# A change to a kernel

A Trainium2 kernel in Tile for eight cores. Each change is traced through the code before it is run; then its result is given, and at the end why.

## The inputs

From the reference program:

~~~python
D_MODEL = 1024
BATCH = 1
SEQ = 256
DEPTH = 1
MOBA_HEAD_DIM = 64
MOBA_HEADS = (D_MODEL // 2) // MOBA_HEAD_DIM
MOBA_WIDTH = MOBA_HEADS * MOBA_HEAD_DIM
MOBA_BLOCK = 256
MOBA_TOPK = 3
Q_BLOCK = 128
GLA_HEADS = 4
GLA_VAL_DIM = (D_MODEL // 2) // GLA_HEADS
GLA_KEY_DIM = GLA_VAL_DIM // 2
GLA_VWIDTH = GLA_HEADS * GLA_VAL_DIM
GLA_KWIDTH = GLA_HEADS * GLA_KEY_DIM
GLA_GATE_RANK = 16
GLA_GATE_TAU = 16.0
GLA_CHUNK = 64
MIX_WIDTH = MOBA_WIDTH + GLA_VWIDTH
IN_COLS = 3 * MOBA_WIDTH + 2 * GLA_KWIDTH + 2 * GLA_VWIDTH + GLA_GATE_RANK
D_FF = 256 * ((8 * D_MODEL // 3 + 255) // 256)
CONV_WIDTH = 3
ROPE_THETA = 10000.0
EPS = 1e-6
kernel_name = "hymba_moba_gla_convglu"
_drawn_inputs = setup_float32
def setup_float32(seed: int = 0) -> dict:
    key = jax.random.key(0)
    ks = jax.random.split(key, 16)
    f32 = jnp.float32
    D, L = D_MODEL, DEPTH
    nrm = lambda k, shape, fan: jax.random.normal(k, shape, f32) * (fan ** -0.5)
    return {
        "x": jax.random.normal(ks[0], (BATCH, SEQ, D), f32),
        "attn_norm_g": 1.0 + 0.02 * jax.random.normal(ks[1], (L, D), f32),
        "w_in": nrm(ks[2], (L, D, IN_COLS), D),
        "w_gate_up": nrm(ks[3], (L, GLA_GATE_RANK, GLA_KWIDTH), GLA_GATE_RANK),
        "b_gate": 0.1 * jax.random.normal(ks[4], (L, GLA_KWIDTH), f32),
        "gla_norm_g": 1.0 + 0.02 * jax.random.normal(ks[5], (L, GLA_HEADS, GLA_VAL_DIM), f32),
        "w_out": nrm(ks[6], (L, MIX_WIDTH, D), MIX_WIDTH),
        "ffn_norm_g": 1.0 + 0.02 * jax.random.normal(ks[7], (L, D), f32),
        "w_ffn_up": nrm(ks[8], (L, D, 2 * D_FF), D),
        "conv_w": nrm(ks[9], (L, CONV_WIDTH, 2 * D_FF), CONV_WIDTH),
        "conv_b": 0.02 * jax.random.normal(ks[10], (L, 2 * D_FF), f32),
        "w_ffn_down": nrm(ks[11], (L, D_FF, D), D_FF),
        "final_norm_g": 1.0 + 0.02 * jax.random.normal(ks[12], (D,), f32),
    }
def setup_float32(seed=0):
    import zlib
    import numpy as np
    out = dict(_drawn_inputs(seed))
    spreads = {}
    factors = {'attn_norm_g': 2.83,
     'b_gate': 3.184,
     'gla_norm_g': 6.462,
     'ffn_norm_g': 4.105,
     'conv_b': 4.192,
     'final_norm_g': 2.892}
    for name, (base, spread) in spreads.items():
        noise = np.random.default_rng([zlib.crc32(name.encode()), seed]).standard_normal(out[name].shape)
        drawn = base * np.exp(spread * noise) if base else spread * noise
        out[name] = __import__('jax').numpy.asarray(drawn.astype(out[name].dtype))
    for name, factor in factors.items():
        out[name] = (out[name] * factor).astype(out[name].dtype)
    return out
def setup_inputs():
    return {k: jnp.asarray(v).astype(jnp.bfloat16) for k, v in setup_float32(0).items()}
~~~

## The kernel

This version passes the check below.

~~~python
import contextlib
import numpy as np
import ml_dtypes
import concourse.bass as bass
from concourse import mybir
BF = mybir.dt.bfloat16
F32 = mybir.dt.float32
AF = mybir.ActivationFunctionType
OP = mybir.AluOpType
AX = mybir.AxisListType
RG = [list(range(8))]
S = 256
EPS = 1e-6
FT = [(0, 128), (128, 128), (256, 96)]
def input_shard_spec():
    ax = ("core_a", "core_b", "hbm")
    return {"w_out": (None, None, ax), "w_ffn_down": (None, ax, None)}
def _consts():
    bf = ml_dtypes.bfloat16
    p = np.arange(128)[:, None]
    pos = np.arange(S, dtype=np.float64)[None, :]
    ang = pos / (10000.0 ** ((p % 32) / 32.0))
    sel = [(4 * (p % 16) + q == np.arange(64)[None, :]).astype(np.float32) for q in range(4)]
    j = np.arange(64)[None, :]
    sel += [((p % 16 == j // 4) & (p // 16 == 2 * (j % 4) + c)).astype(np.float32) for c in range(2)]
    k = np.arange(64)
    blk = np.where(k[:, None] // 4 == k[None, :] // 4, 1.0 / 1024, 0.0).astype(np.float32)
    blk = np.concatenate([blk, np.zeros_like(blk)])
    return (np.concatenate([np.cos(ang), np.sin(ang)], 1).astype(bf),
            np.concatenate(sel, 1).astype(bf), blk)
def kernel(tc, ins, outs):
    nc = tc.nc
    dcs_np, sel_np, blk_np = _consts()
    dcs_d = nc.inline_tensor(dcs_np, name="c_dcs")
    sel_d = nc.inline_tensor(sel_np, name="c_sel")
    blk_d = nc.inline_tensor(blk_np, name="c_blk")
    pe, ve, ac, gp, sy = nc.tensor, nc.vector, nc.scalar, nc.gpsimd, nc.sync
    w_in = ins["w_in"][0].rearrange("(k p) c -> p k c", p=128)
    x_d = ins["x"][0]
    ET = mybir.EngineType
    with tc.sbuf_pool(name="sb", bufs=1) as P, tc.psum_pool(name="ps", bufs=1) as Q, \
            tc.manual_schedule(engines={ET.PE, ET.Activation, ET.DVE, ET.SP, ET.Pool}), contextlib.ExitStack() as stack:
        def sb(shape, dt, name):
            return P.tile(shape, dt, name=name)
        def ps(shape, dt, name, bank):
            return Q.tile(shape, dt, name=name, tag=f"b{bank}")
        xin = [sb([128, 1024], BF, f"x{i}") for i in range(2)]
        prm = sb([8, 128], BF, "prm")
        dcs = sb([128, 512], BF, "dcs")
        wA = sb([128, 8, 16], BF, "wA")
        wB = sb([128, 8, 2, 64], BF, "wB")
        wD = sb([128, 8, 2, 64], BF, "wD")
        wC = sb([128, 8, 4, 64], BF, "wC")
        gup = sb([128, 64], BF, "gup")
        bB = sb([128, 64], BF, "bB")
        gB = sb([128, 64], BF, "gB")
        sy.dma_start(out=xin[0][:], in_=x_d[0:128, :])
        pid = sy.partition_id()
        gpid = gp.partition_id()
        o64 = pid * 64
        hh = pid // 2
        oth = (hh * 4 + 1 - pid) * 64
        ac.dma_start(out=prm[:], in_=ins["attn_norm_g"][0].rearrange("(k p) -> k p", p=128))
        ac.dma_start(out=xin[1][:], in_=x_d[128:256, :])
        ac.preload_act_table_set("natural_log_exp_and_others")
        sy.dma_start(out=wA[:], in_=w_in[:, :, 3072:3088])
        sy.dma_start(out=wB[:, :, 0, :], in_=w_in[:, :, bass.ds(hh * 64 + 1536, 64)])
        sy.dma_start(out=gup[:], in_=ins["w_gate_up"][0][:, bass.ds(hh * 64, 64)].unsqueeze(0).to_broadcast([8, 16, 64]))
        sy.dma_start(out=wB[:, :, 1, :], in_=w_in[:, :, bass.ds(hh * 64 + 1792, 64)])
        sy.dma_start(out=bB[:], in_=ins["b_gate"][0, bass.ds(hh * 64, 64)].partition_broadcast(128))
        sy.dma_start(out=wD[:, :, 1, :], in_=w_in[:, :, bass.ds(o64 + 512, 64)])
        sy.dma_start(out=dcs[:], in_=dcs_d[:])
        sy.dma_start(out=wD[:, :, 0, :], in_=w_in[:, :, bass.ds(o64, 64)])
        sy.dma_start(out=wC[:, :, 0, :], in_=w_in[:, :, bass.ds(o64 + 2560, 64)])
        sy.dma_start(out=wC[:, :, 1, :], in_=w_in[:, :, bass.ds(o64 + 2048, 64)])
        sy.dma_start(out=wC[:, :, 2, :], in_=w_in[:, :, bass.ds(oth + 2048, 64)])
        sy.dma_start(out=wC[:, :, 3, :], in_=w_in[:, :, bass.ds(o64 + 1024, 64)])
        gcol = sb([128, 1], BF, "gcol")
        sy.dma_start(out=gB[:], in_=ins["gla_norm_g"].rearrange("o h d -> o (h d)")[0, bass.ds(o64, 64)].partition_broadcast(128))
        wO = sb([128, 8, 128], BF, "wO")
        wo_d = ins["w_out"][0].rearrange("(s r q) d -> s q r d", s=2, q=64)
        for s in range(2):
            sy.dma_start(out=wO[s * 64:(s + 1) * 64], in_=wo_d[s])
        sy.dma_start(out=gcol[:], in_=ins["ffn_norm_g"].rearrange("o d -> d o")[bass.ds(pid * 128, 128), :])
        cvr = sb([8, 352], BF, "cvr")
        sy.dma_start(out=cvr[0:6, :], in_=ins["conv_w"][0].rearrange("j (h c) -> (j h) c", h=2)[:, bass.ds(pid * 352, 352)])
        sy.dma_start(out=cvr[6:8, :], in_=ins["conv_b"].rearrange("o (h c) -> (o h) c", h=2)[:, bass.ds(pid * 352, 352)])
        wU = [sb([128, 4, 2, 352], BF, f"wU{k}") for k in range(2)]
        wu_d = ins["w_ffn_up"][0].rearrange("(k p) (h c) -> p k h c", p=128, h=2)
        def load_up(k, h, c0, c1):
            sy.dma_start(out=wU[k][:, :, h, c0:c1], in_=wu_d[:, k * 4:k * 4 + 4, h, bass.ds(pid * 352 + c0, c1 - c0)])
        for k in range(2):
            for h in range(2):
                load_up(k, h, 0, 256)
        load_up(0, 0, 256, 352)
        wF = sb([128, 3, 1024], BF, "wF")
        wf_d = ins["w_ffn_down"][0]
        sel = sb([128, 384], BF, "sel")
        blk = sb([128, 64], F32, "blk")
        fs = [sb([128, 1], F32, f"fs{a}") for a in range(2)]
        for f in fs:
            gp.memset(f[:], 0.0)
        fg = sb([64, 256], BF, "fg")
        one = sb([128, 128], BF, "one")
        ve.memset(one[:], 1.0)
        wrm = sb([128, 512], BF, "wrm")
        ve.memset(wrm[:], 0.0)
        eps = sb([128, 1], F32, "eps")
        ve.memset(eps[:], EPS)
        inv1k = sb([128, 1], BF, "inv1k")
        ve.memset(inv1k[:], 1.0 / 1024)
        m4 = sb([128, 4], F32, "m4")
        bd = sb([128, 4, 64], BF, "bd")
        wAT = sb([128, 128], BF, "wAT")
        wG = sb([128, 8, 64], BF, "wG")
        irs = sb([128, 2], F32, "irs")
        dr = sb([128, 2, 128], BF, "dr")
        q2 = sb([128, 256], BF, "q2")
        kr = sb([128, 256], BF, "kr")
        qh = sb([128, 4, 2, 32], BF, "qh")
        for t in (q2[64:128, :], kr[64:128, :], qh[0:64, :, 1, :], qh[64:128, :, 0, :]):
            ve.memset(t, 0.0)
        c18 = sb([128, 192], BF, "c18")
        ve.memset(c18[:], 0.125)
        ident = sb([128, 128], BF, "ident")
        U = sb([128, 128], BF, "U")
        Bm = sb([128, 128], BF, "Bm")
        Dm = sb([128, 128], BF, "Dm")
        mneg = sb([128, 128], BF, "mneg")
        kh = sb([128, 4, 256], BF, "kh")
        msk = sb([128, 2, 192], BF, "msk")
        hs = [sb([128, 2, 258], BF, f"hs{t}") for t in range(3)]
        xsl = sb([128, 2, 128], BF, "xsl")
        csR = sb([128, 2, 256], F32, "csR")
        R = sb([128, 256], F32, "R")
        gp.affine_select(ident[:], one[:], [[1, 128]], OP.is_equal, 0.0, base=0, channel_multiplier=-1)
        gp.affine_select(U[:], one[:], [[1, 128]], OP.is_ge, 0.0, base=0, channel_multiplier=-1)
        gp.affine_select(Bm[:], one[:], [[32, 4], [0, 32]], OP.is_ge, 0.0, base=15, channel_multiplier=-1)
        gp.tensor_tensor(Dm[:], U[:], Bm[:], OP.subtract)
        gp.affine_select(mneg[:], wrm[:, 0:128], [[-1, 128]], OP.is_ge, 1e30, base=0, channel_multiplier=1)
        for h in range(4):
            ve.memset(kh[:, h], 0.0)
        dup = [sb([128, 2, 64], BF, f"dup{i}") for i in range(2)]
        rot = sb([128, 2, 2, 32], BF, "rot")
        for i in range(2):
            gp.affine_select(dup[i][:], wrm[:, 0:128].rearrange("p (c n) -> p c n", c=2), [[0, 2], [-1, 64]], OP.not_equal, 1.0,
                             base=-64 * i, channel_multiplier=1)
        for c in range(2):
            gp.affine_select(rot[:, :, c, :], wrm[:, 0:64].rearrange("p (s n) -> p s n", s=2), [[-64, 2], [-1, 32]],
                             OP.not_equal, (-1.0, 1.0)[c], base=(-32, 0)[c], channel_multiplier=1)
        for r in range(2):
            gp.affine_select(msk[:, r, 0:128], c18[:, 0:128], [[64, 4], [1, 32]], OP.is_ge, 0.0, base=32 * r,
                             channel_multiplier=-1)
            gp.affine_select(msk[:, r, 128:192], c18[:, 0:64], [[64, 2], [1, 32]], OP.is_ge, 0.0, base=32 * r,
                             channel_multiplier=-1)
        for t in range(3):
            gp.memset(hs[t][:, :, 0:2], 0.0)
        def warm(n, bank):
            w = ps([128, 512], F32, f"wm{nc.next_id()}", bank)
            for _ in range(n):
                pe.matmul(w[:], lhsT=wrm[:, 0:128], rhs=wrm[:], start=True, stop=True)
        warm(4, 5)
        ss = sb([128, 2], F32, "ss")
        rs = sb([128, 2], F32, "rs")
        junk = sb([128, 1024], BF, "junk")
        xT = sb([128, 8, 256], BF, "xT")
        gat = sb([128, 8], F32, "gat")
        pg = ps([128, 8], BF, "pg", 7)
        pxT = [[ps([128, 4, 128], BF, f"pxT{i}{b}", ((0, 1), (3, 4))[i][b]) for b in range(2)] for i in range(2)]
        def ev(i, k0, k1):
            ve.tensor_tensor(xT[:, k0:k1, i * 128:(i + 1) * 128], pxT[i][k0 // 4][:, k0 % 4:k0 % 4 + k1 - k0, :],
                             gat[:, k0:k1].unsqueeze(2).to_broadcast([128, k1 - k0, 128]), OP.mult)
        ve.tensor_reduce(m4[:], ident[:].rearrange("p (m e r) -> p e m r", m=2, e=4), AX.XY, OP.add)
        gp.tensor_tensor(bd[:], gup[:].unsqueeze(1).to_broadcast([128, 4, 64]), m4[:].unsqueeze(2).to_broadcast([128, 4, 64]), OP.mult)
        pe.transpose(pg[:], prm[0:8, :], ident[0:8, 0:8])
        ve.tensor_copy(gat[:], pg[:])
        wap = ps([128, 128], BF, "wap", 6)
        for i in range(2):
            for k in range(8):
                pe.transpose(pxT[i][k // 4][:, k % 4, :], xin[i][:, k * 128:(k + 1) * 128], ident[:])
                if (i, k) == (1, 3):
                    pe.transpose(wap[:], wA[:].rearrange("p k r -> p (k r)"), ident[:])
            ac.activation(junk[:], xin[i][:], AF.Square, accum_out=ss[:, i:i + 1])
        ev(0, 0, 4)
        ev(0, 4, 6)
        ve.tensor_copy(wAT[:], wap[:])
        ev(0, 6, 8)
        ev(1, 0, 4)
        ev(1, 4, 8)
        wGp = [ps([128, 4, 64], F32, f"wGp{m}", (2, 5)[m]) for m in range(2)]
        for m in range(2):
            g = slice(64 * m, 64 * m + 64)
            pe.matmul(wGp[m][:].rearrange("p e c -> p (e c)"), lhsT=wAT[g, :], rhs=bd[g].rearrange("p e c -> p (e c)"), start=True, stop=True)
        lms = sb([128, 2], F32, "lms")
        rs16 = sb([128, 2], BF, "rs16")
        nrs = sb([128, 2], F32, "nrs")
        ac.activation(lms[:], ss[:], AF.Ln, bias=eps[:], scale=1.0 / 1024)
        ac.activation(rs16[:], lms[:], AF.Exp, scale=-0.5)
        ac.activation(irs[:], lms[:], AF.Exp, scale=0.5)
        ac.activation(rs[:], lms[:], AF.Exp, scale=-0.5)
        for m in range(2):
            ac.copy(wG[:, 4 * m:4 * m + 4, :], wGp[m][:])
        R_p = ps([128, 256], F32, "R_p", 7)
        for i in range(2):
            pe.matmul(R_p[:, i * 128:(i + 1) * 128], lhsT=rs16[:, i:i + 1].to_broadcast([128, 128]), rhs=ident[:], start=True, stop=True)
        ac.copy(R[:], R_p[:])
        for i in range(2):
            ve.tensor_scalar(dr[:, i, :], ident[:], irs[:, i:i + 1], None, OP.mult)
        qk = ps([128, 256], F32, "qk", 4)
        def proj(ks):
            for k in ks:
                pe.matmul(qk[:], lhsT=wD[:, k].rearrange("p s c -> p (s c)"), rhs=xT[:, k, :], start=(k == 0), stop=(k == 7))
        gqk = ps([128, 256], F32, "gqk", 3)
        def gproj(ks):
            for k in ks:
                pe.matmul(gqk[:], lhsT=wB[:, k].rearrange("p s c -> p (s c)"), rhs=xT[:, k, :], start=(k == 0), stop=(k == 7))
        za = sb([128, 2, 64], F32, "za")
        rc = sb([128, 2, 256], BF, "rc")
        ls = sb([128, 2, 2, 64], BF, "ls")
        gqs = sb([128, 256], BF, "gqs")
        rf = sb([128, 4], F32, "rf")
        qx = sb([128, 256], BF, "qx")
        kx = sb([128, 4, 256], BF, "kx")
        mx = sb([128, 2], F32, "mx")
        sm = sb([128, 2], F32, "sm")
        pr = sb([128, 384], BF, "pr")
        vn = sb([128, 2, 194], BF, "vn")
        gp.memset(vn[:, :, 192:193], 1.0)
        ex = sb([128, 2, 64], F32, "ex")
        gs = sb([128, 2, 64], F32, "gs")
        AT = sb([128, 6, 2, 32], BF, "AT")
        ATf = AT[:].rearrange("p j r t -> p (j r t)")
        osq = sb([128, 2, 128], BF, "osq")
        ors = sb([128, 2], F32, "ors")
        yn = sb([128, 2, 128], BF, "yn")
        yT = sb([128, 256], BF, "yT")
        pt = sb([128, 384], BF, "pt")
        hv = [slice(i * 128, (i + 1) * 128) for i in range(2)]
        Y = sb([128, 8, 256], BF, "Y")
        X1 = sb([128, 8, 256], BF, "X1")
        SSs = [sb([128, 8], F32, f"SS{i}") for i in range(2)]
        xr = sb([128, 2, 128], BF, "xr")
        drs = [sb([128, 1024], BF, f"drecv{a}") for a in range(2)]
        FGs = [sb([64, 8, 256], BF, f"FG{a}") for a in range(2)]
        cc = stack.enter_context(tc.collective(
            replica_groups=RG, shared_outs=[t[:] for t in (Y, X1, *SSs, xr, *drs, *FGs)], sems=19))
        ve.tensor_tensor(csR[:, 0], dcs[:, 0:256], R[:], OP.mult)
        gp.tensor_tensor(csR[:, 1], dcs[:, 256:512], R[:], OP.mult)
        zn = [ps([128, 64], F32, f"zn{i}", i) for i in range(2)]
        zm = sb([128, 2, 64], F32, "zm")
        def zproj(i, ks):
            for k in ks:
                pe.matmul(zn[i][:], lhsT=xT[:, k, i * 128:(i + 1) * 128], rhs=wG[:, k, :], start=(k == 0), stop=False)
        gproj(range(4))
        for i in range(2):
            zproj(i, range(8))
            pe.matmul(zn[i][:], lhsT=dr[:, i, :], rhs=bB[:], start=False, stop=True)
        gproj(range(4, 8))
        for i in range(2):
            ac.activation(za[:, i], zn[i][:], AF.Abs, scale=rs[:, i:i + 1])
            if i == 1:
                ve.tensor_tensor(gqs[:], gqk[:], R[:], OP.mult)
            ve.tensor_scalar(zm[:, i], zn[i][:], 0.0, rs[:, i:i + 1], OP.min, OP.mult)
        ac.activation(za[:], za[:], AF.Exp, scale=-1.0)
        ac.activation(za[:], za[:], AF.Ln, bias=1.0)
        ve.tensor_scalar(nrs[:], rs[:], -1.0, None, OP.mult)
        ve.tensor_scalar(lms[:], lms[:], -0.5, None, OP.mult)
        proj(range(5))
        gd = [ps([128, 256], F32, f"gd{s}", (0, 6)[s]) for s in range(2)]
        for s in (0, 1):
            pe.matmul(gd[s][:], lhsT=dup[s][:].rearrange("p c n -> p (c n)"), rhs=gqs[:], start=True, stop=True)
        proj(range(5, 8))
        gds = [sb([128, 256], BF, f"gds{s}") for s in range(2)]
        for s in (0, 1):
            ac.copy(gds[s][:], gd[s][:])
        for i in range(2):
            ve.tensor_tensor(ls[:, i], zm[:, i].unsqueeze(1).to_broadcast([128, 2, 64]),
                             za[:, i].unsqueeze(1).to_broadcast([128, 2, 64]), OP.subtract)
        for c in range(2):
            ve.tensor_tensor(rc[:, c], qk[:], csR[:, c], OP.mult)
        G = ps([128, 2, 256], F32, "G", 1)
        l0, l1 = [ls[:, i].rearrange("p c d -> p (c d)") for i in range(2)]
        pe.matmul(G[:, 0, 0:128], lhsT=l0, rhs=U[:], start=True, stop=True)
        pe.matmul(G[:, 0, 128:256], lhsT=l0, rhs=one[:], start=True, stop=False)
        pe.matmul(G[:, 0, 128:256], lhsT=l1, rhs=U[:], start=False, stop=True)
        pe.matmul(G[:, 1, 0:128], lhsT=l0, rhs=Dm[:], start=True, stop=True)
        pe.matmul(G[:, 1, 128:256], lhsT=l1, rhs=Dm[:], start=True, stop=True)
        r_p = ps([128, 2, 64], F32, "r_p", 7)
        for i in range(2):
            for k in range(8):
                pe.matmul(r_p[:, i], lhsT=xT[:, k, i * 128:(i + 1) * 128], rhs=wC[:, k, 0, :], start=(k == 0), stop=(k == 7))
        qkr = [ps([64, 256], F32, f"qkr{s}", (2, 5)[s]) for s in range(2)]
        for c in range(2):
            for s in (1, 0):
                pe.matmul(qkr[s][:], lhsT=ident[:, 64 * s:64 * s + 64] if c == 0 else rot[:, s].rearrange("p a n -> p (a n)"),
                          rhs=rc[:, c], start=(c == 0), stop=(c == 1))
        G4 = G[:, 0].rearrange("p (j r t) -> p j r t", j=4, r=2)
        for r in range(2):
            lo = slice(64 * r, 64 * r + 64)
            ac.activation(rf[lo, :], G4[lo, :, r, 15], AF.Copy, scale=1.0 / 16)
        ac.activation(qx[:], G[:, 1], AF.Exp, scale=1.0 / 16)
        def kexp(j):
            n = 64 * (j + 1)
            ac.activation(kx[:, j, 0:n], G[:, 0, 0:n], AF.Exp, bias=rf[:, j:j + 1], scale=-1.0 / 16)
        def khat(j):
            n = 64 * (j + 1)
            ve.tensor_tensor(kh[:, j, 0:n], gds[1][:, 0:n], kx[:, j, 0:n], OP.mult)
        sc = [ps([128, 128 * (i + 1)], F32, f"sc{i}", (4, 2)[i])[:] for i in range(2)]
        def smax(i):
            ve.tensor_reduce(mx[:, i:i + 1], sc[i][:], AX.X, OP.min)
        def sexp(i):
            ac.activation(pr[:, 128 * i:128 * (2 * i + 1)], sc[i][:], AF.Exp, bias=mx[:, i:i + 1], scale=-1.0)
        v_p = [ps([128, 192], F32, f"v_p{i}", (3, 5)[i]) for i in range(2)]
        def vproj(i, ks=range(8)):
            for k in ks:
                pe.matmul(v_p[i][:], lhsT=xT[:, k, i * 128:(i + 1) * 128],
                          rhs=wC[:, k].rearrange("p s c -> p (s c)")[:, 64:256], start=(k == 0), stop=(k == 7))
        pA = [ps([128, 192], F32, f"pA{r}", (0, 6)[r]) for r in range(2)]
        def gscore(jc):
            for j, c in jc:
                for r in range(2):
                    pe.matmul(pA[r][:, c * 32:(c + 1) * 32], lhsT=kh[:, j, 128 * (c // 4):128 * (c // 4) + 128],
                              rhs=qh[:, j, r, :], start=True, stop=True)
        def amask(c0, c1):
            for r in range(2):
                ve.tensor_tensor(AT[:, c0:c1, r, :], pA[r][:, c0 * 32:c1 * 32].rearrange("p (j t) -> p j t", t=32),
                                 msk[:, r, c0 * 32:c1 * 32].rearrange("p (j t) -> p j t", t=32), OP.mult)
        def gateexp(i):
            ac.activation(ex[:, i], r_p[:, i], AF.Exp, scale=nrs[:, i:i + 1])
        def vals(i, c0, c1):
            ve.tensor_tensor(vn[:, i, c0:c1], v_p[i][:, c0:c1], rs[:, i:i + 1].to_broadcast([128, c1 - c0]), OP.mult)
        oy = [ps([128, (193, 128)[i]], F32, f"oy{i}", (1, 7)[i]) for i in range(2)]
        def osquare(i):
            ac.activation(osq[:, i], oy[i][:, 0:128], AF.Square, accum_out=ors[:, i:i + 1])
        def ors_ln(i):
            ac.activation(ors[:, i:i + 1], ors[:, i:i + 1], AF.Ln, bias=eps[:], scale=1.0 / 128)
        def ors_exp(i):
            ac.activation(ors[:, i:i + 1], ors[:, i:i + 1], AF.Exp, bias=lms[:, i:i + 1], scale=-0.5)
        def ynat(i):
            ve.scalar_tensor_tensor(yn[:, i, 64:128], oy[i][:, 0:64], ors[:, i:i + 1], gs[:, i], OP.mult, OP.mult)
        def ymoba(i):
            ve.tensor_tensor(yn[:, i, 0:64], oy[i][:, 128:192], sm[:, i:i + 1].to_broadcast([128, 64]), OP.mult)
        kexp(0)
        kexp(1)
        for r in range(2):
            lo = slice(64 * r, 64 * r + 64)
            ve.tensor_tensor(qh[lo, :, r, :], *[t[lo, :].rearrange("p (j r t) -> p j r t", j=4, r=2)[:, :, r, :] for t in (gds[0], qx)], OP.mult)
        khat(0)
        khat(1)
        kexp(2)
        ac.copy(kr[0:64, :], qkr[1][:])
        ve.tensor_scalar(q2[0:64, :], qkr[0][:], -0.125, None, OP.mult)
        khat(2)
        kexp(3)
        vproj(0, range(2))
        gscore(((0, 0), (1, 1)))
        vproj(0, range(2, 4))
        amask(0, 2)
        khat(3)
        gateexp(0)
        gateexp(1)
        pe.matmul(sc[0], lhsT=ident[:], rhs=mneg[:], start=True, stop=False)
        pe.matmul(sc[1][:, 128:256], lhsT=ident[:], rhs=mneg[:], start=True, stop=False)
        pe.matmul(sc[0], lhsT=q2[:, 0:128], rhs=kr[:, 0:128], start=False, stop=True)
        pe.matmul(sc[1][:, 128:256], lhsT=q2[:, 128:256], rhs=kr[:, 128:256], start=False, stop=True)
        pe.matmul(sc[1][:, 0:128], lhsT=q2[:, 128:256], rhs=kr[:, 0:128], start=True, stop=True)
        vproj(0, range(4, 8))
        smax(0)
        smax(1)
        for i in range(2):
            ac.activation(ex[:, i], ex[:, i], AF.Ln, bias=1.0)
        gscore(((2, 2), (2, 4), (3, 3), (3, 5)))
        sexp(0)
        vals(0, 0, 128)
        vals(0, 128, 192)
        ac.activation(ex[:], ex[:], AF.Exp, scale=-1.0)
        sexp(1)
        vproj(1, range(3))
        pt_p = ps([128, 128], BF, "pt_p", 4)
        pe.transpose(pt_p[:], pr[:, 0:128], ident[:])
        pe.matmul(oy[0][:, 0:128], lhsT=ATf[:, 0:128], rhs=vn[:, 0, 0:128], start=True, stop=True)
        vproj(1, range(3, 7))
        ve.tensor_tensor(gs[:], r_p[:], gB[:].unsqueeze(1).to_broadcast([128, 2, 64]), OP.mult)
        for i in range(2):
            gp.tensor_copy(xsl[:, i, :], xin[i][:, bass.ds(gpid * 128, 128)])
        gp.tensor_tensor(gs[:], gs[:], ex[:], OP.mult)
        osquare(0)
        ors_ln(0)
        ors_exp(0)
        ve.tensor_copy(pt[:, 0:128], pt_p[:])
        pe.matmul(oy[0][:, 128:193], lhsT=pt[:, 0:128], rhs=vn[:, 0, 128:193], start=True, stop=True)
        vproj(1, range(7, 8))
        amask(2, 6)
        pt_q = ps([128, 256], BF, "pt_q", 2)
        for b in (1, 2):
            pe.transpose(pt_q[:, (b - 1) * 128:b * 128], pr[:, b * 128:(b + 1) * 128], ident[:])
        ac.copy(pt[:, 128:384], pt_q[:])
        ve.reciprocal(sm[:, 0:1], oy[0][:, 192:193])
        vals(1, 0, 128)
        ymoba(0)
        pe.matmul(oy[1][:], lhsT=ATf[:, 128:256], rhs=vn[:, 0, 0:128], start=True, stop=False)
        pe.matmul(oy[1][:], lhsT=ATf[:, 256:384], rhs=vn[:, 1, 0:128], start=False, stop=True)
        ynat(0)
        vals(1, 128, 192)
        osquare(1)
        ors_ln(1)
        ors_exp(1)
        yTp = ps([128, 256], BF, "yTp", 6)
        qv = [slice(q * 64, (q + 1) * 64) for q in range(4)]
        x1p = [ps([128, 64], F32, f"x1p{q}", (5, 1, 3)[q]) for q in range(3)]
        om1 = ps([128, 65], F32, "om1", 0)
        pe.transpose(yTp[:, hv[0]], yn[:, 0], ident[:])
        pe.matmul(om1[:], lhsT=pt[:, 128:256], rhs=vn[:, 0, 128:193], start=True, stop=False)
        pe.matmul(om1[:], lhsT=pt[:, 256:384], rhs=vn[:, 1, 128:193], start=False, stop=True)
        ve.tensor_copy(yT[:, hv[0]], yTp[:, hv[0]])
        ve.reciprocal(sm[:, 1:2], om1[:, 64:65])
        ve.tensor_tensor(yn[:, 1, 0:64], om1[:, 0:64], sm[:, 1:2].to_broadcast([128, 64]), OP.mult)
        ynat(1)
        warm(2, 2)
        for q in range(3):
            pe.matmul(x1p[q][:], lhsT=xsl[:, q // 2, :], rhs=ident[:, qv[q % 2]], start=True, stop=False)
        pe.transpose(yTp[:, hv[1]], yn[:, 1], ident[:])
        ve.tensor_copy(yT[:, hv[1]], yTp[:, hv[1]])
        ac.preload_act_table_set("abs_reciprocal_sqrt_and_small")
        gcf = sb([128, 1], F32, "gcf")
        def send(i, out, in_, **kw):
            n = cc.remote_dma_broadcast_einops(out, in_, remote_sem=cc.sems[i], **kw)
            cc.wait_inc(cc.sems[i], n, acquire=[out])
        for q in range(4):
            send((0, 9, 16, 17)[q], Y[:, :, qv[q]], yT[:, qv[q]], repeat="R p f -> S p R f")
        ve.tensor_copy(gcf[:], gcol[:])
        x1g = sb([128, 256], BF, "x1g")
        sqs = sb([128, 256], BF, "sqs")
        x1o = sb([128, 2, 8, 16], BF, "x1o")
        x1n = sb([128, 2, 128], BF, "x1n")
        ssp = ps([128, 2], F32, "ssp", 4)
        sso = [sb([128, 1], F32, f"sso{i}") for i in range(2)]
        def rowsq(i):
            pe.matmul(ssp[:, i:i + 1], lhsT=sqs[:, hv[i]], rhs=inv1k[:], start=True, stop=True)
            ve.tensor_copy(sso[i][:], ssp[:, i:i + 1])
        def outproj(q):
            for r in range(8):
                pe.matmul(x1p[q][:], lhsT=wO[:, r, :], rhs=Y[:, r, qv[q]], start=False, stop=(r == 7))
        def x1out(q):
            ve.tensor_tensor(x1g[:, qv[q]], x1p[q][:], gcf[:].to_broadcast([128, 64]), OP.mult)
            ac.activation(sqs[:, qv[q]], x1p[q][:], AF.Square)
        def x1own(q):
            ac.copy(x1o[:, :, 2 * q:2 * q + 2, :], x1p[q][:].rearrange("p (s a t) -> p a s t", a=2, t=16))
        for q in range(2):
            outproj(q)
            x1out(q)
        x1p.append(ps([128, 64], F32, "x1p3", 6))
        pe.matmul(x1p[3][:], lhsT=xsl[:, 1, :], rhs=ident[:, qv[1]], start=True, stop=False)
        cvT = sb([128, 3, 8], F32, "cvT")
        cvp = ps([128, 3, 8], BF, "cvp", 7)
        for t, (c0, cn) in enumerate(FT):
            pe.transpose(cvp[0:cn, t, :], cvr[:, c0:c0 + cn], ident[0:8, 0:8])
        ve.tensor_copy(cvT[:, 0:2, :], cvp[:, 0:2, :])
        ve.tensor_copy(cvT[0:96, 2, :], cvp[0:96, 2, :])
        def cv(t, j, h):
            cn = FT[t][1]
            return cvT[0:cn, t, j * 2 + h:j * 2 + h + 1]
        dg = sb([96, 2, 3, 96], BF, "dg")
        dg1 = sb([128, 3, 128], BF, "dg1")
        warm(1, 2)
        outproj(2)
        x1out(2)
        rowsq(0)
        outproj(3)
        x1out(3)
        ve.memset(wU[0][0:1, 0, 1, 256:257], 0.0)
        for k, h in ((0, 1), (1, 0), (1, 1)):
            load_up(k, h, 256, 352)
        for q in range(4):
            x1own(q)
        for i, sl in ((1, slice(0, 64)), (10, slice(64, 128)), (3, None), (2, hv[1])):
            if sl is None:
                send(i, SSs[0][:].unsqueeze(2), sso[0][:], repeat="R p f -> S p R f")
            else:
                send(i, X1[:, :, sl], x1g[:, sl], repeat="R p f -> S p R f")
        hT = [sb([128, 256], BF, f"hT{t}") for t in range(3)]
        hps = [[ps([128, 2, 128], F32, f"hp{t}{b}", (t, 6 - t)[b]) for b in range(2)] for t in range(2)]
        hp2 = [ps([128, 256], F32, f"hp2{h}", (2, 0)[h]) for h in range(2)]
        def hreg(t, h, lo, n):
            cn = FT[t][1]
            return hp2[h][0:cn, lo:lo + n] if t == 2 else hps[t][lo // 128][:, h, lo % 128:lo % 128 + n]
        def up(t, lo, n, hs_=(0, 1), ks=range(8)):
            c0, cn = FT[t]
            for h in hs_:
                for k in ks:
                    pe.matmul(hreg(t, h, lo, n), lhsT=wU[k // 4][:, k % 4, h, c0:c0 + cn], rhs=X1[:, k, lo:lo + n],
                              start=(k == 0), stop=(k == 7))
        up(0, 0, 64)
        up(0, 64, 64, (0,))
        rowsq(1)
        up(0, 64, 64, (1,))
        tot = [sb([128, 1], F32, f"tot{i}") for i in range(2)]
        def rsum(i):
            ve.tensor_reduce(tot[i][:], SSs[i][:], AX.X, OP.add)
        rsum(0)
        for j in range(3):
            ve.tensor_scalar(dg1[:, j, :], ident[:], cv(1, j, 0), None, OP.mult)
        for h in range(1):
            for j in range(3):
                ve.tensor_scalar(dg[:, h, j, :], ident[0:96, 0:96], cv(2, j, h), None, OP.mult)
        send(12, SSs[1][:].unsqueeze(2), sso[1][:], repeat="R p f -> S p R f")
        xnp = ps([128, 2, 128], BF, "xnp", 3)
        for a in range(2):
            pe.transpose(xnp[:, a, :], x1o[:, a].rearrange("p s t -> p (s t)"), ident[:])
        tot16 = [sb([128, 1], BF, f"tot16{i}") for i in range(2)]
        rbp = ps([128, 256], F32, "rbp", 7)
        rb = sb([128, 256], F32, "rb")
        def rstd(i):
            ac.activation(tot16[i][:], tot[i][:], AF.Abs_reciprocal_sqrt, bias=eps[:])
        def rbc(i):
            pe.matmul(rbp[:, hv[i]], lhsT=tot16[i][:].to_broadcast([128, 128]), rhs=ident[:], start=True, stop=True)
            ve.tensor_copy(rb[:, hv[i]], rbp[:, hv[i]])
        def scale(t, hs_, lo, n):
            cn = FT[t][1]
            if t == 2:
                ve.tensor_tensor(hs[t][0:cn, hs_, 2:258], hreg(t, hs_, 0, 256), rb[0:cn, :], OP.mult)
                return
            ve.tensor_tensor(hs[t][0:cn, hs_, 2 + lo:2 + lo + n], hreg(t, hs_, lo, n),
                             rb[0:cn, lo:lo + n].unsqueeze(1).to_broadcast([cn, 2, n]), OP.mult)
        gts = [sb([128, 256], BF, f"gt{t}") for t in range(3)]
        def silu(t, g, vbias):
            cn = FT[t][1]
            ac.activation(gts[t][0:cn, :], g, AF.Silu, bias=cv(t, 3, 0) if vbias else 0.0)
        def gate(t, v):
            cn = FT[t][1]
            v4, g4 = [y.rearrange("p (s a t) -> p s a t", a=2, t=16) for y in (v, gts[t][0:cn, :])]
            o4 = hT[t][0:cn, :].rearrange("p (a s t) -> p s a t", a=2, t=16)
            if t < 2:
                ve.tensor_tensor(o4, v4, g4, OP.mult)
            else:
                for a in range(2):
                    ve.scalar_tensor_tensor(o4[:, :, a, :], v4[:, :, a, :], cv(t, 3, 1), g4[:, :, a, :], OP.add, OP.mult)
        cw = [sb([128, 3, 256], BF, f"cw{t}") for t in range(2)]
        cg = sb([128, 256], BF, "cg")
        cg1 = sb([128, 128], BF, "cg1")
        cp = sb([128, 2, 128], BF, "cp")
        def taps(t, js=(2, 1, 0)):
            for j in js:
                ac.activation(cw[t][:, j, :], hs[t][:, 1, j:j + 256], AF.Copy, scale=cv(t, j, 1))
        def tapsum(t, js=(1, 0)):
            for j in js:
                if j == 1:
                    ve.scalar_tensor_tensor(cw[t][:, 2, :], cw[t][:, 2, :], cv(t, 3, 1), cw[t][:, j, :], OP.add, OP.add)
                else:
                    ve.tensor_tensor(cw[t][:, 2, :], cw[t][:, 2, :], cw[t][:, j, :], OP.add)
        def gtap(j):
            if j == 2:
                ve.tensor_scalar(cg[:], hs[0][:, 0, 2:258], cv(0, 2, 0), cv(0, 3, 0), OP.mult, OP.add)
            else:
                ve.scalar_tensor_tensor(cg[:], hs[0][:, 0, j:j + 256], cv(0, j, 0), cg[:], OP.mult, OP.add)
        both = slice(0, 2)
        rstd(0)
        up(1, 0, 128, (0,), range(7))
        rbc(0)
        rsum(1)
        rstd(1)
        up(1, 0, 128, (0,), range(7, 8))
        scale(0, both, 0, 128)
        up(1, 0, 128, (1,))
        ac.copy(x1n[:], xnp[:])
        send(4, xr[:], x1n[:], rearrange="R (S t) a d -> S (R t) a d", sizes=dict(t=16))
        ve.memset(wF[0:1, :, 0:1], 0.0)
        for t, (c0, cn) in enumerate(FT):
            sy.dma_start(out=wF[0:cn, t, :], in_=wf_d[c0:c0 + cn, :])
        sy.dma_start(out=sel[:], in_=sel_d[:])
        sy.dma_start(out=blk[:], in_=blk_d[:])
        sy.dma_start(out=fg[:], in_=ins["final_norm_g"].rearrange("(q j) -> q j", q=4).partition_broadcast(16))
        ac.preload_act_table_set("silu_and_others")
        for h in range(1, 2):
            for j in range(3):
                ve.tensor_scalar(dg[:, h, j, :], ident[0:96, 0:96], cv(2, j, h), None, OP.mult)
        up(0, 128, 128, (0,))
        up(0, 128, 128, (1,), range(4))
        rbc(1)
        up(0, 128, 128, (1,), range(4, 8))
        scale(1, both, 0, 128)
        gp.tensor_scalar(cg1[:], hs[1][:, 0, 2:130], cv(1, 2, 0), cv(1, 3, 0), OP.mult, OP.add)
        for j in (1, 0):
            gp.tensor_scalar(cp[:, j, :], hs[1][:, 0, j:j + 128], cv(1, j, 0), None, OP.mult)
            gp.tensor_tensor(cg1[:], cg1[:], cp[:, j, :], OP.add)
        scale(0, both, 128, 128)
        gtap(2)
        taps(0)
        up(1, 128, 128)
        gtap(1)
        scale(1, both, 128, 128)
        gtap(0)
        up(2, 0, 256)
        taps(1, (2,))
        silu(0, cg[:], False)
        taps(1, (1, 0))
        tapsum(0, (1,))
        scale(2, 0, 0, 256)
        tapsum(0, (0,))
        gate(0, cw[0][:, 2, :])
        hc1 = ps([128, 128], F32, "hc1", 7)
        for j in range(3):
            pe.matmul(hc1[:], lhsT=dg1[:, j, :], rhs=hs[1][:, 0, 128 + j:256 + j], start=(j == 0), stop=(j == 2))
        ac.activation(gts[1][:, 0:128], cg1[:], AF.Silu)
        ac.activation(gts[1][:, 128:256], hc1[:], AF.Silu, bias=cv(1, 3, 0))
        tapsum(1, (1,))
        scale(2, 1, 0, 256)
        tapsum(1, (0,))
        gate(1, cw[1][:, 2, :])
        hc2 = [ps([96, 256], F32, f"hc2{h}", 1 + h) for h in range(2)]
        def conv_pe(h):
            for j in range(3):
                pe.matmul(hc2[h][:], lhsT=dg[:, h, j, :], rhs=hs[2][0:96, h, j:j + 256], start=(j == 0), stop=(j == 2))
        dps = [[[None, None], [None, None]], [[None, None], [None, None]]]
        DB = (((3, 4), (5, 6)), ((0, 7), (1, 2)))
        def down(t, a, hs_=(0, 1), es=range(2)):
            cn = FT[t][1]
            for h in hs_:
                for e in es:
                    if t == 0:
                        dps[a][h][e] = ps([128, 256], F32, f"dp{a}{h}{e}", DB[a][h][e])
                    pe.matmul(dps[a][h][e][:], lhsT=hT[t][0:cn, a * 128:(a + 1) * 128],
                              rhs=wF[0:cn, t, h * 512 + e * 256:h * 512 + e * 256 + 256], start=(t == 0), stop=(t == 2))
        conv_pe(0)
        down(0, 0)
        conv_pe(1)
        down(0, 1, (0,))
        silu(2, hc2[0][:], True)
        ac.preload_act_table_set("abs_reciprocal_sqrt_and_small")
        gate(2, hc2[1][:])
        for t, a, h in ((1, 0, 0), (1, 0, 1), (2, 0, 0), (2, 0, 1), (1, 1, 0), (2, 1, 0)):
            down(t, a, (h,))
        for t in range(3):
            down(t, 1, (1,), (0,))
        dpl = [ps([128, 128], F32, f"dpl{i}", (2, 4)[i]) for i in range(2)]
        for i in range(2):
            for t in range(3):
                cn = FT[t][1]
                pe.matmul(dpl[i][:], lhsT=hT[t][0:cn, 128:256], rhs=wF[0:cn, t, 768 + i * 128:896 + i * 128], start=(t == 0), stop=(t == 2))
        od = outs[0][0].rearrange("(s a t) (q j) -> a (t q) s j", s=8, a=2, q=4)
        for a in range(2):
            ds_ = sb([128, 1024], BF, f"dsend{a}")
            for h in range(2):
                ve.tensor_copy(ds_[:, h * 512:h * 512 + 256], dps[a][h][0][:])
                if (a, h) != (1, 1):
                    ac.copy(ds_[:, h * 512 + 256:h * 512 + 512], dps[a][h][1][:])
                else:
                    for i in range(2):
                        ac.copy(ds_[:, 768 + i * 128:896 + i * 128], dpl[i][:])
                if (a, h) == (1, 1):
                    pieces = ((13, slice(512, 768)), (18, slice(768, 1024)))
                else:
                    pieces = ((((5, 14), (6,))[a][h], slice(h * 512, h * 512 + 512)),)
                for i, hs_ in pieces:
                    send(i, drs[a][:, hs_], ds_[:, hs_], rearrange="R (S t) d -> S (R t) d", sizes=dict(t=16))
        fin = [ps([64, 256], F32, f"fin{a}", (3, 5)[a]) for a in range(2)]
        def resid(a):
            for c in range(2):
                pe.matmul(fin[a][:, c * 128:(c + 1) * 128], lhsT=sel[:, 256 + c * 64:320 + c * 64], rhs=xr[:, a, :],
                          start=(c == 0), stop=False)
        resid(0)
        fr = [sb([64, 1], F32, f"fr{a}") for a in range(2)]
        ft = [ps([64, 1], F32, f"ft{a}", (4, 6)[a]) for a in range(2)]
        fj = [sb([64, 256], BF, f"fj{a}") for a in range(2)]
        fo = [sb([64, 256], BF, f"fo{a}") for a in range(2)]
        fw = [sb([64, 256], BF, f"fw{a}") for a in range(2)]
        def fsum(a, qs):
            for q in qs:
                pe.matmul(fin[a][:], lhsT=sel[:, q * 64:(q + 1) * 64], rhs=drs[a][:, q * 256:(q + 1) * 256], start=False, stop=(q == 3))
        def fsq(a):
            ac.activation(fj[a][:], fin[a][:], AF.Square, accum_out=fs[a][0:64])
        def fmean(a):
            pe.matmul(ft[a][:], lhsT=blk[:], rhs=fs[a][:], start=True, stop=True)
        def frstd(a):
            ac.activation(fr[a][:], ft[a][:], AF.Abs_reciprocal_sqrt, bias=eps[0:64])
        fsum(0, range(2))
        fsum(0, range(2, 4))
        fsq(0)
        ve.tensor_tensor(fw[0][:], fin[0][:], fg[:], OP.mult)
        resid(1)
        fsum(1, range(3))
        fmean(0)
        fsum(1, range(3, 4))
        frstd(0)
        ve.tensor_scalar(fo[0][:], fw[0][:], fr[0][:], None, OP.mult)
        fsq(1)
        ve.tensor_tensor(fw[1][:], fin[1][:], fg[:], OP.mult)
        fmean(1)
        frstd(1)
        ve.tensor_scalar(fo[1][:], fw[1][:], fr[1][:], None, OP.mult)
        for a, i, p0, p1, q in ((0, 7, 0, 32, sy), (0, 15, 32, 64, ac), (1, 8, 0, 32, sy), (1, 11, 32, 64, sy)):
            send(i, FGs[a][p0:p1], fo[a][p0:p1], repeat="R p f -> S p R f")
            q.dma_start(out=od[a, p0:p1], in_=FGs[a][p0:p1])
~~~

## The check

Each version is built for the chip and then run in the instruction-level simulator with its race detector on. The run must end, and the outputs must be finite and agree with the reference within bounds. A version can fail by a data race, a semaphore race, a deadlock, NaN or inf, wrong values, a read of memory that it has not written, or a refusal by the build. The simulator fills memory that was never written with NaN and refuses most reads of bytes that still belong to an earlier tile. Tile gives a tile its slot at its first write; tiles of one tag take their slots in the order in which the code first writes them, while other ready work may be reordered; a deadlock over slots is found when the kernel is built.

## Change 1, to the kernel above

~~~diff
--- before.py
+++ after.py
@@ -541,13 +541,11 @@
         cp = sb([128, 2, 128], BF, "cp")
         def taps(t, js=(2, 1, 0)):
             for j in js:
-                ac.activation(cw[t][:, j, :], hs[t][:, 1, j:j + 256], AF.Copy, scale=cv(t, j, 1))
+                f, b = (AF.Identity, cv(t, 3, 1)) if j == 2 else (AF.Copy, 0.0)
+                ac.activation(cw[t][:, j, :], hs[t][:, 1, j:j + 256], f, bias=b, scale=cv(t, j, 1))
         def tapsum(t, js=(1, 0)):
             for j in js:
-                if j == 1:
-                    ve.scalar_tensor_tensor(cw[t][:, 2, :], cw[t][:, 2, :], cv(t, 3, 1), cw[t][:, j, :], OP.add, OP.add)
-                else:
-                    ve.tensor_tensor(cw[t][:, 2, :], cw[t][:, 2, :], cw[t][:, j, :], OP.add)
+                ve.tensor_tensor(cw[t][:, 2, :], cw[t][:, 2, :], cw[t][:, j, :], OP.add)
         def gtap(j):
             if j == 2:
                 ve.tensor_scalar(cg[:], hs[0][:, 0, 2:258], cv(0, 2, 0), cv(0, 3, 0), OP.mult, OP.add)
@@ -557,32 +555,32 @@
         rstd(0)
         up(1, 0, 128, (0,), range(7))
         rbc(0)
+        ac.copy(x1n[:], xnp[:])
         rsum(1)
         rstd(1)
+        ac.preload_act_table_set("silu_and_others")
         up(1, 0, 128, (0,), range(7, 8))
         scale(0, both, 0, 128)
         up(1, 0, 128, (1,))
-        ac.copy(x1n[:], xnp[:])
         send(4, xr[:], x1n[:], rearrange="R (S t) a d -> S (R t) a d", sizes=dict(t=16))
         ve.memset(wF[0:1, :, 0:1], 0.0)
+        scale(1, both, 0, 128)
+        gp.tensor_scalar(cg1[:], hs[1][:, 0, 2:130], cv(1, 2, 0), cv(1, 3, 0), OP.mult, OP.add)
+        for j in (1, 0):
+            gp.tensor_scalar(cp[:, j, :], hs[1][:, 0, j:j + 128], cv(1, j, 0), None, OP.mult)
+            gp.tensor_tensor(cg1[:], cg1[:], cp[:, j, :], OP.add)
         for t, (c0, cn) in enumerate(FT):
             sy.dma_start(out=wF[0:cn, t, :], in_=wf_d[c0:c0 + cn, :])
         sy.dma_start(out=sel[:], in_=sel_d[:])
         sy.dma_start(out=blk[:], in_=blk_d[:])
         sy.dma_start(out=fg[:], in_=ins["final_norm_g"].rearrange("(q j) -> q j", q=4).partition_broadcast(16))
-        ac.preload_act_table_set("silu_and_others")
-        for h in range(1, 2):
-            for j in range(3):
-                ve.tensor_scalar(dg[:, h, j, :], ident[0:96, 0:96], cv(2, j, h), None, OP.mult)
+        for j in range(2):
+            ve.tensor_scalar(dg[:, 1, j, :], ident[0:96, 0:96], cv(2, j, 1), None, OP.mult)
         up(0, 128, 128, (0,))
         up(0, 128, 128, (1,), range(4))
         rbc(1)
+        ve.tensor_scalar(dg[:, 1, 2, :], ident[0:96, 0:96], cv(2, 2, 1), None, OP.mult)
         up(0, 128, 128, (1,), range(4, 8))
-        scale(1, both, 0, 128)
-        gp.tensor_scalar(cg1[:], hs[1][:, 0, 2:130], cv(1, 2, 0), cv(1, 3, 0), OP.mult, OP.add)
-        for j in (1, 0):
-            gp.tensor_scalar(cp[:, j, :], hs[1][:, 0, j:j + 128], cv(1, j, 0), None, OP.mult)
-            gp.tensor_tensor(cg1[:], cg1[:], cp[:, j, :], OP.add)
         scale(0, both, 128, 128)
         gtap(2)
         taps(0)
~~~

### Trace

**Step 1. Hunks in order.**
- `taps`: for `j == 2` the function becomes `AF.Identity` with `bias=cv(t, 3, 1)`; for `j` of 1 and 0 it stays `AF.Copy` with an explicit `bias=0.0`. Touches `cw[t]`, `hs[t]`, `cvT`.
- `tapsum`: both trips become a plain `ve.tensor_tensor` add into `cw[t][:, 2, :]`.
- `ac.copy(x1n[:], xnp[:])` moves up, before `rsum(1)`/`rstd(1)`. Touches `xnp` (bank 3) and `x1n`.
- `preload_act_table_set("silu_and_others")` moves up to right after `rstd(1)`.
- `scale(1, both, 0, 128)` and the five Pool instructions on `cg1`/`cp` move up, after the `wF` memset and before the `sy` loads. Touches `hps[1][0]` (bank 1), `rb`, `hs[1]`.
- The three `dg[:, 1, j, :]` builds split: `j` of 0 and 1 before `up(0, 128, 128, ...)`, `j` of 2 after `rbc(1)`.
- No tile, tag, semaphore index or shape is added.

**Step 2. Is the bias counted exactly once?** Before, for t=0: `cw2 = h2*c2`, then `tapsum(0,(1,))` gives `cw2 + bias + cw1`, then `tapsum(0,(0,))` adds `cw0`. After: the ACT pass writes `c2*h2 + bias`, then `cw1`, then `cw0` are added. The Trainium skill gives ACTIVATE as `func(scale * in + bias)`, so Identity yields exactly that. For t=1, `taps(1, (2,))` puts the bias in, and `taps(1, (1, 0))` takes the Copy arm with 0.0. For t=2 neither function is called: `gate(2, hc2[1][:])` still adds `cv(t, 3, 1)` in its own branch. So the bias appears once per tile, with index 3*2+1 = 7 of `cvT`, the same column as before.

Rounding: one bf16 rounding now falls after the bias rather than before it. The bias has spread near 0.02*4.192 = 0.084, so the roundings are of the same size as those already present. No value fault.

**Step 3. Are the new ACT operands legal and written?** `cv(t, 3, 1)` for t of 0 and 1 is `cvT[0:128, t, 7:8]`, an fp32 `[128, 1]` in SBUF. `silu(2, ..., True)` hands the same kind of operand to `bias`. It is written by `ve.tensor_copy(cvT[:, 0:2, :], cvp[:, 0:2, :])`, which covers all eight columns of t=0 and t=1, before `outproj(2)`. `cvp` gets those columns from transposing `cvr[0:8]`, rows 6 and 7 of which come from `conv_b`. The scale stays a `[128, 1]` operand as before. A Copy whose bias is an immediate 0.0 adds nothing; whether the builder objects to a spelled-out zero is not visible, but a numeric bias is an ordinary argument here, as the `else 0.0` of `silu` shows.

**Step 4. Does the active table set hold every function now run under it?** ACT order after the change: `rstd(0)`, `copy x1n`, `rstd(1)`, silu preload, then `taps(0)` (Identity, Copy, Copy), `taps(1,(2,))`, `silu(0)` and so on. The functions before the preload are Abs_reciprocal_sqrt and copy, under `abs_reciprocal_sqrt_and_small`. No Abs_reciprocal_sqrt remains between this preload and the later `preload_act_table_set("abs_reciprocal_sqrt_and_small")`: the next one is `frstd(0)`. The skill's ScalarE page places copy and identity in every set, so Identity is found in the silu set. No function is missing.

**Step 5. Is `xnp` ready for the earlier copy, and is its bank free?** The two `pe.transpose(xnp[:, a, :], ...)` stand before `rstd(0)`. They read `x1o`, written by the four `x1own` calls on ACT, earlier still. So the copy waits on PE work that precedes it on every queue. While it reads bank 3, PE may be in `up(1, 0, 128, (0,), ...)` in bank 1 or `rbc(0)` in bank 7, and DVE may read bank 7. No bank is shared. The next user of bank 3 is `dp000` in `down(0, 0)`, far later and under the same tag. `x1n` is read only by `send(4, ...)`, which still follows the copy.

**Step 6. Does `scale(1, both, 0, 128)` run before its inputs?** `hreg(1, 0:2, 0, 128)` is `hps[1][0][:, both, 0:128]`, bank 1. The h=0 group is k 0..6, then `rbc(0)` in bank 7, then k=7 with `stop`. Then h=1 runs k 0..7. All sixteen matmuls precede the new place of `scale`. The column of `rb` read is `rb[:, 0:128]`, written by `rbc(0)`; `rbc(1)` writes only 128:256, so being ahead of `rbc(1)` costs nothing.

`scale(0, both, 128, 128)` does need `rb[:, 128:256]`, and it still stands after `rbc(1)`.

**Step 7. PSUM conflicts around the moved scale.** DVE now reads bank 1 while PE issues `up(0, 128, 128, ...)` into `hps[0][1]`, bank 6. `rbc(1)` uses bank 7. Later `up(1, 128, 128)` goes to `hps[1][1]`, bank 5. `hc20` takes bank 1 only at `conv_pe(0)`, after every `up`, and its first write must wait for the release of the bank by this read, now earlier. No same-bank pair arises.

**Step 8. Pool chain, run by hand.** `cg1` reads `hs[1][:, 0, 2:130]`, exactly what `scale` wrote (2+0 to 2+128). For j=1 `cp` reads 1:129; for j=0, 0:128. Columns 0 and 1 come from the early `gp.memset(hs[t][:, :, 0:2], 0.0)`. The operands are SBUF only, so Pool's lack of PSUM access does not matter. The Pool order relative to `send(4)` is unchanged, and no other printed Pool compute sits between the old and new places. `cg1` is consumed much later by `ac.activation(gts[1][:, 0:128], cg1[:], AF.Silu)`.

**Step 9. Can any queue wait in a circle?** DVE: `scale(0)`, memset of `wF`, `scale(1)`, two `dg` builds, the `rb` copy of `rbc(1)`, third `dg`, `scale(0, 128)`. PE: h=1 of `up(1,0,128)`, then `up(0,128,128)` parts, with `rbc(1)`'s matmul needing `tot16[1]` from ACT's `rstd(1)`. ACT's `rstd(1)` needs `rsum(1)` on DVE, which stands before `scale(0)`. Each wait points to something earlier in the text, and each queue keeps text order. `rsum(1)` needs peers' `send(12)`, issued before any of these lines. The `sy` loads of `wF` still wait on the memset, which precedes `scale(1)`.

**Step 10. Are all of `dg` built?** `dg[:, 0, 0..2]` is built before `send(12)`, `dg[:, 1, 0..1]` and `dg[:, 1, 2]` now in two places. `conv_pe(1)` reads h=1, j 0..2, after `down(0, 0)`. Complete.

**Step 11. Weighing.** No race, missing write or cycle was found. The riskiest new access is the Identity pass with a per-partition bias under the earlier silu preload, closed by `ve.tensor_copy(cvT[:, 0:2, :], cvp[:, 0:2, :])` and by identity being in every set. What remains is a builder objection to a function or argument, judged unlikely. The forecast is a pass.

Verdict before the run: it passes the check (chance of passing: 91 in 100).

### Result

The version passed the check.

## Why change 1 passed

A near version read memory that it had not written, or went out of bounds:

~~~text
concourse.bass_interp.WorkerFailure: Worker process crashed during simulation: 1 (exit code 1), 2 (exit code 1), 3 (exit code 1), 4 (exit code 1), 5 (exit code 1), 6 (exit code 1), 7 (exit code 1), 8 (exit code 1)
Worker 1 raised RuntimeError: Attempt to read data for psum tensor hp10_627 (id: 43) accessed memory that's potentially conflicting with
- G_385 (line 46, id: 17)
- oy0_423 (line 46, id: 27)
~~~

From that version to this one:

~~~diff
--- before.py
+++ after.py
@@ -562,4 +562,7 @@
         up(1, 0, 128, (0,), range(7, 8))
         scale(0, both, 0, 128)
+        up(1, 0, 128, (1,))
+        send(4, xr[:], x1n[:], rearrange="R (S t) a d -> S (R t) a d", sizes=dict(t=16))
+        ve.memset(wF[0:1, :, 0:1], 0.0)
         scale(1, both, 0, 128)
         gp.tensor_scalar(cg1[:], hs[1][:, 0, 2:130], cv(1, 2, 0), cv(1, 3, 0), OP.mult, OP.add)
@@ -567,7 +570,4 @@
             gp.tensor_scalar(cp[:, j, :], hs[1][:, 0, j:j + 128], cv(1, j, 0), None, OP.mult)
             gp.tensor_tensor(cg1[:], cg1[:], cp[:, j, :], OP.add)
-        up(1, 0, 128, (1,))
-        send(4, xr[:], x1n[:], rearrange="R (S t) a d -> S (R t) a d", sizes=dict(t=16))
-        ve.memset(wF[0:1, :, 0:1], 0.0)
         for t, (c0, cn) in enumerate(FT):
             sy.dma_start(out=wF[0:cn, t, :], in_=wf_d[c0:c0 + cn, :])
@@ -575,10 +575,10 @@
         sy.dma_start(out=blk[:], in_=blk_d[:])
         sy.dma_start(out=fg[:], in_=ins["final_norm_g"].rearrange("(q j) -> q j", q=4).partition_broadcast(16))
-        for h in range(1, 2):
-            for j in range(3):
-                ve.tensor_scalar(dg[:, h, j, :], ident[0:96, 0:96], cv(2, j, h), None, OP.mult)
+        for j in range(2):
+            ve.tensor_scalar(dg[:, 1, j, :], ident[0:96, 0:96], cv(2, j, 1), None, OP.mult)
         up(0, 128, 128, (0,))
         up(0, 128, 128, (1,), range(4))
         rbc(1)
+        ve.tensor_scalar(dg[:, 1, 2, :], ident[0:96, 0:96], cv(2, 2, 1), None, OP.mult)
         up(0, 128, 128, (1,), range(4, 8))
         scale(0, both, 128, 128)
~~~

The place most easily broken is the moved `scale(1, both, 0, 128)`. It reads `hps[1][0][:, both, 0:128]`, both halves of `hp10` in bank 1. The h=0 half comes from `up(1, 0, 128, (0,), range(7))` and `range(7, 8)`; the h=1 half only from `up(1, 0, 128, (1,))`. In the passing version that line still stands before the moved `scale`, so both halves are written in text order before DVE reads them.

The near version had `scale(1, both, 0, 128)` straight after `scale(0, both, 0, 128)` and `up(1, 0, 128, (1,))` only after the Pool lines. The h=1 half then had no writer before its reader. It is bytes 512 to 1023 of each partition of the bank. `G` spans 2048 bytes and `oy0` 193 × 4 = 772, so both overlap it. `x1p1`, also in bank 1, spans only 256 bytes and is not named. The message lists exactly `G_385` and `oy0_423`. The deciding rule comes from the check's text: the simulator refuses most reads of bytes that still belong to an earlier tile.

The other half of `scale`'s input, `rb[:, 0:128]`, is written by `rbc(0)`, which stands earlier.

On a chip. No chip run of this version is shown, and a pass in the simulator leaves that open.

The trace in hindsight. The forecast was right. Step 6 decided it: it counted sixteen matmuls, h=0 and h=1 with k 0 to 7 each, ahead of the new place of `scale`. Step 11 ranked the Identity pass as the riskiest access, while the near run shows the order in step 6 was the tighter one. Step 3 left open whether the builder accepts Copy with an explicit 0.0 bias; the pass settles that it builds.

To carry over. When a PSUM read is moved earlier past matmul calls, list every half of the tile it reads and check that the call writing each half still stands before it in the text.
